# A change to a kernel

A Trainium2 kernel in raw Bass. Each change is traced through the code before it is run; then its result is given, and at the end why.

## The inputs

From the reference program:

~~~python
D_MODEL = 1024
BATCH = 1
SEQ = 256
DEPTH = 2
GRID_W = 64
CTX_LEN = 256
HEAD_DIM = 64
ROPE_THETA = 10000.0
Q_BLOCK = 128
EPS = 1e-6
B_WIDTH = D_MODEL // 4
B_GROUPS = 4
B_GROUP_DIM = B_WIDTH // B_GROUPS
POOL_WINDOWS = (2, 4, 8, 16)
A_WIDTH = D_MODEL - B_WIDTH
A_Q_HEADS = A_WIDTH // HEAD_DIM
A_KV_HEADS = A_Q_HEADS // 3
A_GROUP = A_Q_HEADS // A_KV_HEADS
A_KV_WIDTH = A_KV_HEADS * HEAD_DIM
A_IN_WIDTH = A_WIDTH + 2 * A_KV_WIDTH + B_WIDTH
D_CH = D_MODEL // 4
C_QK_DIM = HEAD_DIM
C_V_DIM = 2 * HEAD_DIM
C_WIDTH = D_MODEL - D_CH
C_HEADS = C_WIDTH // C_V_DIM
CONV_WIDTH = 31
C_IN_WIDTH = 3 * C_WIDTH + 2 * D_CH
FFN_HIDDEN = -(-8 * D_MODEL // (3 * 256)) * 256
ALPHA = (2.0 * DEPTH) ** 0.25
BETA = (8.0 * DEPTH) ** -0.25
F32 = jnp.float32
N_MEM = 256
N_MIXERS = 2
D_MIX = D_MODEL
ML_HEADS = 4
ML_HEAD_DIM = 192
ML_WIDTH = ML_HEADS * ML_HEAD_DIM
ML_CHUNK = 64
RG_WIDTH = 768
RG_BLOCKS = 8
RG_BLOCK_DIM = RG_WIDTH // RG_BLOCKS
RG_CONV = 4
RG_C = 8.0
def setup_inputs(seed=0):
    out = dict(first_inputs(seed))
    for name, value in second_inputs(seed + 1).items():
        if name != "x":
            out[name + "_2"] = value
    return out
def setup_inputs(seed=0):
    import zlib
    import numpy as np
    out = dict(_drawn_inputs(seed))
    spreads = {}
    factors = {'ab_q_gain': 8.0,
     'ab_k_gain': 8.0,
     'ab_pool_scale': 8.0,
     'cd_lambda_q1': 4.581,
     'cd_lambda_k1': 8.0,
     'cd_lambda_q2': 8.0,
     'cd_lambda_k2': 8.0,
     'cd_subln_gain': 8.0,
     'cd_conv_b': 8.0,
     'cd_conv_ln_g': 8.0,
     'cd_conv_ln_b': 8.0,
     'ada_b': 4.349,
     'mlstm_norm_g_2': 8.0,
     'rglru_conv_b_2': 7.358,
     'rglru_b_a_2': 22.698,
     'rglru_b_x_2': 8.0,
     'ln1_b_2': 3.363,
     'peer_w_q_2': 7.512,
     'peer_subkeys_2': 7.503,
     'peer_u_2': 8.0,
     'peer_v_2': 7.542,
     'ln2_b_2': 3.558}
    for name, (base, spread) in spreads.items():
        noise = np.random.default_rng([zlib.crc32(name.encode()), seed]).standard_normal(out[name].shape)
        drawn = base * np.exp(spread * noise) if base else spread * noise
        out[name] = __import__('jax').numpy.asarray(drawn.astype(out[name].dtype))
    for name, factor in factors.items():
        out[name] = (out[name] * factor).astype(out[name].dtype)
    return out
~~~

## The kernel

This version passes the check below. Parts that the changes do not touch are left out, as marked.

~~~python
import math
from contextlib import ExitStack
import numpy as np
import concourse.bass as bass
from concourse import mybir
ALU = mybir.AluOpType
ACT = mybir.ActivationFunctionType
F32 = mybir.dt.float32
F32R = mybir.dt.float32r
BF16 = mybir.dt.bfloat16
U32 = mybir.dt.uint32
AX_X = mybir.AxisListType.X
P = 128
D = 1024
T = 256
KD = D // P
DEPTH = 2
HD = 64
# ... lines 19 to 28 left out
RB = 96
NRB = 8
RG_C = 8.0
MH = 4
# ... lines 33 to 41 left out
CTX, LAT = 0, 1
Q_ORDER = [0, 3, 1, 4, 2, 5, 6, 9, 7, 10, 8, 11]
def const_layout():
    at, off = {}, 0
# ... lines 46 to 48 left out
        at[name] = (off, off + n)
# ... lines 50 to 52 left out
    at, off = {}, 0
# ... lines 54 to 60 left out
        at[name] = (off, off + n)
        off += n
    return at, off
def stage_list():
    s = [("lambda", "va")]
    for l in range(2):
        s += [(f"ada{l}", "pav" if l == 0 else "pv"), (f"modulate{l}", "v"), (f"project{l}", "pav")]
        s += [(f"attend{l}", "pavg" if l == 0 else "pav")]
        s += [("pool", "pv")] if l == 0 else [("subln", "pav"), ("conv", "pav")]
        for n in ((CTX, LAT) if l == 0 else (LAT,)):
# ... lines 71 to 78 stand in the diff
STAGES = stage_list()
def stages_of(engine, before):
    n = 0
    for name, engines in STAGES:
# ... lines 83 to 85 left out
    raise KeyError(before)
FEATURES, TOKENS = "features", "tokens"
PROJECT = {
    0: [(0, 8, 0, 2 * T, FEATURES, P), (8, 2, 0, 2 * T, TOKENS, P), (10, 2, 0, 2 * T, FEATURES, P)],
# ... lines 90 to 99 stand in the diff
HIDDEN = {"ffn": (FH, 2), "peer": (KEYS // 2, 1)}
# ... lines 101 to 109 stand in the diff
    if n:
        return n
    tiles, unit = HIDDEN[tensor.rstrip("01ab")]
    return tiles * (unit + 1)
def first_block(stage):
    total = 0
    for name, tensor, n in WEIGHTS:
        if name == stage:
            return total
        total += blocks_of(tensor, n)
    raise KeyError(stage)
def blocks_in(stage):
    return sum(blocks_of(tensor, n) for name, tensor, n in WEIGHTS if name == stage)
# ... lines 123 to 135 left out
class Chain:
    def __init__(self, eng, sem):
        self.eng, self.sem, self.n = eng, sem, 0
    def __call__(self, ins):
        self.n += 1
        ins.then_inc(self.sem, 1)
        self.eng.wait_ge(self.sem, self.n)
class RingPlace:
    def __init__(self):
        self.at = 0
    def steps(self, eng, n, unit, step, phases=2):
# ... lines 147 to 154 left out
        base = self.at
# ... lines 156 to 168 left out
def program(nc, a, out):
    ctx = ExitStack()
    with ctx:
        def sb(name, shape, dt=F32):
            return ctx.enter_context(nc.sbuf_tensor(name, shape, dt))
        def sem(name):
            return ctx.enter_context(nc.semaphore(name))
        C_AT, C_N = const_layout()
        Q_AT, Q_N = param_layout()
# ... lines 178 to 181 left out
        res = sb("res", [P, KD, T])
        mod = sb("mod", [P, 2, 48, 2])
        cond = sb("cond", [P, 2, KD, 2])
        gate_w = sb("gate_w", [P, KD, 2 * MH])
# ... lines 186 to 189 left out
        arena = sb("arena", [P, 24064])
# ... lines 191 to 193 left out
        ps = ctx.enter_context(nc.psum_tensor("ps", [P, 8, 512], F32))
        wide = ps[:, 0:4, :].rearrange("p b (c n) -> p (b c) n", c=2)
        pair = ps[:, 4:6, :]
        single = ps[:, 6:8, :]
        def const(name, rows=P, lo_row=0):
            lo, hi = C_AT[name]
            return consts[lo_row:lo_row + rows, lo:hi]
        def param(name, i=0, rows=P, n=1):
            lo = Q_AT[name][0] + i
            return params[0:rows, lo:lo + n]
        def part(off, *dims):
            v = arena[:, off:off + int(np.prod(dims))]
            if len(dims) == 2:
                v = v.rearrange("p (a b) -> p a b", a=dims[0])
            elif len(dims) == 3:
                v = v.rearrange("p (a b c) -> p a b c", a=dims[0], b=dims[1])
            return v
        def over(v, n):
            return v.unsqueeze(1).to_broadcast([v.shape[0], n, v.shape[1]])
        PROJ, MIXED, WORK = 0, 13312, 18432
        proj = part(PROJ, 26, 512)
# ... lines 215 to 220 stand in the diff
        conv_in = part(12288, 2, T + 2 * CPAD)
        probs = part(WORK, 2, 2, 512)
        probsT = part(WORK + 2048, 2, 1024)
        diag = part(WORK + 4096, 4, P)
        h2 = part(0, KD, T)
        gate = part(2048, PHASES, T)
        hid = part(2048 + PHASES * T, PHASES, T)
        HALF = KEYS // 2
# ... lines 229 to 234 left out
        at = 2 * GROUP * KEYS
# ... lines 236 to 259 left out
        stage = {e: sem(f"{n}_stages") for e, n in (("p", "tensor"), ("a", "scalar"), ("v", "vector"), ("g", "gpsimd"))}
        loaded = sem("loaded")
        filled = [sem(f"slot{i}_filled") for i in range(R)]
        block_used = sem("block_used")
        mem_loaded, subk_loaded, rg_loaded = sem("mem_loaded"), sem("subkeys_loaded"), sem("rg_loaded")
        tile_out = [sem("even_tile_out"), sem("odd_tile_out")]
# ... lines 266 to 282 left out
        m_cast, m_weight, m_mask, m_score, m_st, m_sum, m_head = (sem(n) for n in (
# ... lines 284 to 298 left out
        def enter(eng, name):
            for e in "pavg":
                n = stages_of(e, name)
                if n:
                    eng.wait_ge(stage[e], n)
        def units_of(l):
            units = []
            if l == 0:
                for s in (CTX, LAT):
                    for n, head in enumerate(Q_ORDER):
                        j, half, kv = n // 2, n % 2, head // 3
                        assert half == kv % 2
                        rows = slice(half * HD, (half + 1) * HD)
# ... lines 312 to 317 left out
            elif l == 1:
                for h in range(6):
                    for t in range(2):
                        units.append(dict(
                            nk=2 * T, diff=True, rows=(0, P),
                            q=[proj[r * HD:(r + 1) * HD, h, t * P:(t + 1) * P] for r in range(2)],
                            k=[proj[r * HD:(r + 1) * HD, 6 + h, :] for r in range(2)],
                            v=lambda c, h=h: proj[:, 12 + h, c * P:(c + 1) * P],
                            out=mixed[:, h, t * P:(t + 1) * P]))
            else:
                for h in range(4):
                    j, half = h // 2, h % 2
                    rows = slice(half * HD, (half + 1) * HD)
# ... lines 331 to 338 stand in the diff
            return ps[:, 2 * (i % 2):2 * (i % 2) + 2, 0:nk]
        def m_tiles(h, first):
            half = slice((h % 2) * HD, (h % 2 + 1) * HD)
            return [(slice(0, P), first + h), (half, first + 4 + h // 2)]
        def rg_tiles():
            return [proj[0:RB, 0:8, T:2 * T], proj[0:RB, 8:16, T:2 * T], proj[0:RB, 16:24, 0:T],
                    proj[0:RB, 16:24, T:2 * T], mixed[0:RB, 0:8, T:2 * T]]
        block = ctx.enter_context(nc.Block())
        @block.sync
        def _(sp):
            for dst, src in ((cond[:, 0, :, :], a["cond"]), (x[:, CTX, :, :], a["ctx"]), (x[:, LAT, :, :], a["x"]),
                             (params[:, :], a["params"]), (consts[:, :], a["consts"]), (gate_w[:, :, :], a["gate_w"])):
                sp.dma_start(dst, src).then_inc(loaded, 16)
            place = RingPlace()
            def fetch(t, i, blk):
                slot, _, seq, _ = blk
                src = t[i, :, :] if isinstance(i, int) else t[bass.ds(i, 1), :, :].rearrange("o p n -> (o p) n")
                if not isinstance(seq, int) or seq >= R:
                    sp.wait_ge(block_used, seq - (R - 1))
# ... lines 358 to 360 left out
            def stream_hidden(w_in, w_out, t0, n, unit):
                def one(i, par, b):
                    for j in range(unit):
                        fetch(w_in, (i + (2 + t0)) * unit + j, b[j])
                    fetch(w_out, i + t0, b[unit])
# ... lines 366 to 376 left out
        def _(pool):
            chain = Chain(pool, chain_g)
            g_ = nc.gpsimd
            def pool_windows():
# ... lines 381 to 385 left out
                for s in range(2):
# ... lines 387 to 393 left out
                    for g, S in enumerate((S2, S4, S8, S16)):
                        rows, n = slice((g % 2) * 64, (g % 2 + 1) * 64), g // 2
                        last = g_.tensor_tensor(pooled[rows, n, :], S[rows, n, 16:16 + T], inv[rows, n, :], ALU.mult)
                    chain(last)
# ... lines 398 to 411 stand in the diff
                def one(it):
                    for b in range(2):
                        at = bass.ds(it * (2 * GROUP) + b * GROUP, GROUP)
                        pool.wait_ge(hot_j_made, it * 2 + (2 * base + b + 1))
                        if not isinstance(it, int) or it + base:
                            pool.wait_ge(g_ready[b], it + base)
                        nc.gpsimd.tensor_tensor(hot_w[:, b, 2], hot_j[:, b],
                                                over(weight3[:, 2, at], HALF),
                                                ALU.mult).then_inc(hot_w_ready[b], 1)
# ... lines 421 to 423 left out
                pool.drain().then_inc(stage["g"], 1)
            def choose(l):
# ... lines 426 to 438 left out
                def products(h):
                    pool.wait_ge(k_place, base + h + 1)
                    for t in range(2):
                        for i in range(2):
                            rows = picked[:, 4 * h + 2 * i + t]
# ... lines 444 to 449 left out
                products(PH - 1)
                pool.drain().then_inc(stage["g"], 1)
            for l in (2, 3):
# ... lines 453 to 461 stand in the diff
            for e in "pav":
                pool.wait_ge(stage[e], stages_of(e, "hidden3b") + 1)
            pool.dma_start(out, x[:, LAT, :, :]).then_inc(stored, 16)
            pool.wait_ge(stored, 16)
        @block.tensor
        def _(pe):
# ... lines 468 to 470 left out
            mm = nc.tensor.matmul
            def leave():
                pe.drain().then_inc(stage["p"], 1)
            def wait_filled(blk):
                slot, turn, _, _ = blk
                pe.wait_ge(filled[slot], (turn + 1) * 16)
            def ada(l):
# ... lines 478 to 489 left out
                def one(n, par, b):
                    for k in range(KD):
                        wait_filled(b[k])
                        for c in range(2):
                            last = mm(ps[0:2, 2 * par + c, :], cond[:, 1, k, :],
                                      ring[:, b[k][0], c * 512:(c + 1) * 512], start=(k == 0), stop=(k == KD - 1))
                        last.then_inc(block_used, 1)
                    if n:
                        turn(n - 1)
# ... lines 499 to 501 left out
            def project(src, runs):
                for _, n, t0, nt, form, width in runs:
                    def one(m, par, b):
                        wait_filled(b[0])
                        if isinstance(m, int):
                            if n_out[par] + m // 2:
                                pe.wait_ge(tile_out[par], n_out[par] + m // 2)
                        else:
                            pe.wait_ge(tile_out[par], m // 2 + n_out[par])
                        w = ring[:, b[0][0], 0:KD * width].rearrange("p (k c) -> p k c", k=KD)
                        if form == FEATURES:
                            for k in range(KD):
                                last = mm(pair[0:width, par, 0:nt], w[:, k, :], src[:, k, t0:t0 + nt],
                                          start=(k == 0), stop=(k == KD - 1))
                        else:
                            for t in range(nt // P):
                                for k in range(KD):
                                    last = mm(pair[:, par, t * P:(t + 1) * P],
                                              src[:, k, t0 + t * P:t0 + (t + 1) * P], w[:, k, :],
                                              start=(k == 0), stop=(k == KD - 1))
                        last.then_inc(block_used, 1)
                    place.steps(pe, n, 1, one)
# ... lines 524 to 530 stand in the diff
                    pe.wait_ge(squared, n_mean[0] + i + 1)
                    if n_mean[0] + i >= 2:
                        pe.wait_ge(normed, n_mean[0] + i - 1)
                    mm(pair[:, i % 2, 0:n], const(ones), work[:, (i % 2) * 512:(i % 2) * 512 + n],
# ... lines 535 to 537 left out
            def project_early(l):
# ... lines 539 to 541 left out
                def product(n, b):
                    _, t0, nt, form = tiles[n]
# ... lines 544 to 556 left out
                    last.then_inc(block_used, 1)
# ... lines 558 to 583 left out
            def attend(l):
# ... lines 585 to 609 left out
                def heads(i):
# ... lines 611 to 615 left out
                    lo, m = u["rows"]
# ... lines 617 to 644 left out
            def out_project(name, tiles):
                enter(pe, name)
                def one(i, par, b):
                    rhs, rows = tiles[i]
                    wait_filled(b[0])
                    last = accumulate(rhs, b[0], rows, i == 0, i == len(tiles) - 1)
                    last.then_inc(block_used, 1)
# ... lines 652 to 666 left out
            def hidden(name, n, unit, opens=True, ends=True):
                enter(pe, name)
                base, w_base = n_hid[0], split_before(name) - first_block(name)
                def go_in(t, ph, blks):
                    if not isinstance(t, int) or t >= PHASES:
                        pe.wait_ge(hid_ready, t + (base - 2))
                    for j, b in enumerate(blks):
# ... lines 674 to 677 left out
                        last.then_inc(block_used, 1)
                def go_out(t, ph, b, first=False, final=False):
# ... lines 680 to 686 left out
                    last.then_inc(block_used, 1)
# ... lines 688 to 709 left out
            def conv_norm():
                enter(pe, "conv")
                for i, src in enumerate((conved, work[:, 512:1024].rearrange("p (k t) -> p k t", k=2))):
                    if i:
                        pe.wait_ge(conv_a, 2)
                    for k in range(2):
                        last = mm(pair[:, i, 0:T], const("mean_256"), src[:, k, :],
                                  start=(k == 0), stop=(k == 1))
# ... lines 718 to 735 stand in the diff
                    if h >= 2:
                        pe.wait_ge(m_weight, 3 * (h - 1))
                    for i, at in enumerate((2304, 2560)):
                        last = mm(pair[:, h % 2, i * T:(i + 1) * T], const("head_rows", MH)[:, h * P:(h + 1) * P],
                                  work[0:MH, at:at + T], start=True, stop=True)
# ... lines 741 to 771 left out
            def mlstm_norm():
# ... lines 773 to 783 left out
            def rglru():
# ... lines 785 to 788 left out
                for g in range(2 * NRB):
                    dst = ps[0:RB, g // 2, (g % 2) * T:(g % 2 + 1) * T]
# ... lines 791 to 793 left out
            def choose(l):
# ... lines 795 to 797 left out
                def query(m, b):
# ... lines 799 to 804 left out
                    last.then_inc(block_used, 1)
# ... lines 806 to 825 left out
            def spread(l, h):
                enter(pe, f"spread{l}{h}")
                base = (2 * (l - 2) + (h == "b")) * (T // (2 * GROUP))
                def one(it):
                    for b in range(2):
                        pe.wait_ge(hot_ready[b], it + (base + 1))
                        pe.wait_ge(hot_w_ready[b], it + (base + 1))
                        if not isinstance(it, int) or it + base:
                            pe.wait_ge(g_kept[b], it + base)
                        for u in range(GROUP):
                            for c in range(3):
                                last = mm(single[:, b, u * HALF:(u + 1) * HALF], hot_i[:, b, :, u],
                                          hot_w[:, b, c, :, u], start=(c == 0), stop=(c == 2))
                        last.then_inc(g_ready[b], 1)
# ... lines 840 to 843 left out
            for l in range(2):
# ... lines 845 to 851 left out
                    conv_norm()
                for n in ((CTX, LAT) if l == 0 else (LAT,)):
                    lo = n * T if l == 0 else 0
                    out_project(f"out{l}{n}", [(mixed[:, k, lo:lo + T], P) for k in range(KD)])
# ... lines 856 to 896 stand in the diff
                for blk in b:
                    part_of(blk)
            place.steps(eng, 2, unit, lambda i, ph, b: parts(b))
            make(0, 0)
            place.steps(eng, 1, unit + 1, lambda i, ph, b: (parts(b), make(1, 1)))
            place.steps(eng, 1, unit + 1, lambda i, ph, b: (parts(b), make(2, 2)))
            def one(i, ph, b):
                parts(b)
                make(i + 3, ph)
            place.steps(eng, n - 4, unit + 1, one, PHASES)
            place.steps(eng, 2, 1, lambda i, ph, b: parts(b))
            make(n - 1, (n - 1) % PHASES)
        @block.scalar
        def _(act):
            place = RingPlace()
            n_unit, n_ln, n_hid, n_sq = [0], [0], [0], [0]
# ... lines 913 to 922 stand in the diff
                    act.wait_ge(block_used, first_block(f"project{l}") + n + 1)
                    f(proj[:, j, 0:nt], pair[:, n % 2, 0:nt], ACT.Copy).then_inc(mixed_out, 1)
                    if l == 0 and n < len(ROPE[0]):
# ... lines 926 to 928 left out
                        f(work[:, (n % 2) * 512:(n % 2 + 1) * 512], proj[:, j, :], ACT.Square).then_inc(squared, 1)
# ... lines 930 to 935 left out
                    if l == 1 and n == GLU - 1:
                        act.wait_ge(mixed_out, len(project_tiles(0)) + GLU)
                        f(glu_gate, proj[:, 20:22, 0:T], ACT.Sigmoid).then_inc(conv_a, 1)
# ... lines 939 to 941 left out
            def root(dst, src, eps):
                f(dst, src, ACT.Sqrt, bias=eps_col[0:dst.shape[0], eps:eps + 1]).then_inc(rooted, 1)
# ... lines 944 to 959 left out
            def attend(l):
# ... lines 961 to 973 left out
                def heads(i):
                    u = units[i]
                    act.wait_ge(o_ready, base + i + 1)
                    lo, m = u["rows"]
                    f(u["out"], single[lo:lo + m, i % 2, 0:P if u["diff"] else 2 * P], ACT.Copy).then_inc(o_out, 1)
# ... lines 979 to 988 left out
            def norm(s, ln, k12, follow=None):
# ... lines 990 to 995 left out
                def high(k):
                    act.wait_ge(ln_x, KD * n_ln[0] + k + 1)
                    if follow == "split":
                        f(x_split[:, 0, k, :], x[:, s, k, :], ACT.Copy).then_inc(x_high, 1)
# ... lines 1000 to 1003 left out
                for k in range(KD):
                    act.wait_ge(ln_scaled, KD * n_ln[0] + k + 1)
                    f(x[:, s, k, :], res[:, k, :], ACT.Identity, bias=param(f"ln{ln}b{k12}", k)).then_inc(ln_x, 1)
# ... lines 1007 to 1011 left out
            def hidden(name, n, unit, func, at, dst, after=None):
                enter(act, name)
                base = n_hid[0]
                def high(b):
                    slot, turn, seq, w = b
                    act.wait_ge(filled[slot], (turn + 1) * 16)
                    act.wait_ge(block_used, seq - (SPLIT - 1))
                    f(w_split[:, w, 0, :], ring[:, slot, :], ACT.Copy).then_inc(w_high, 1)
                def one(t, ph):
                    act.wait_ge(block_used, after_input(name, t, unit))
                    if not isinstance(t, int) or t >= PHASES:
                        act.wait_ge(hid_ready, t + (base - 2))
                    f(dst[:, ph, :], ps[:, 4 + ph, at:at + T], func).then_inc(gate_ready, 1)
# ... lines 1025 to 1029 left out
            def spread(l, h):
                enter(act, f"spread{l}{h}")
                base = (2 * (l - 2) + (h == "b")) * (T // (2 * GROUP))
                with act.Fori(0, T // (2 * GROUP)) as it:
                    for b in range(2):
                        act.wait_ge(g_ready[b], it + (base + 1))
                        f(arena[:, bass.ds(it * 1024 + b * 512, 512)], single[:, b, :], ACT.Copy).then_inc(g_kept[b], 1)
# ... lines 1037 to 1041 left out
            for l in range(2):
# ... lines 1043 to 1049 left out
                if l == 1:
# ... lines 1051 to 1056 left out
                    for k in range(2):
                        act.wait_ge(conv_v, 2)
                        f(mixed[:, 6 + k, 0:T], conved[:, k, :], ACT.Silu,
                          bias=param("conv_bb", k), scale=param("conv_g", k)).then_inc(conv_a, 1)
                    leave()
                for n in ((CTX, LAT) if l == 0 else (LAT,)):
                    enter(act, f"out{l}{n}")
                    norm(n, l, 1, "shift")
# ... lines 1065 to 1076 stand in the diff
                        if h >= 2:
                            act.wait_ge(m_sum, h - 1)
                            act.wait_ge(m_head, h - 1)
                        for c in range(2):
                            at = (2 * (h % 2) + c) * T
                            f(work[:, at:at + T], pair[:, h % 2, 0:T], ACT.Exp, scale=-1.0,
                              bias=cols[:, c * MH + h:c * MH + h + 1]).then_inc(m_weight, 1)
                        f(work[:, 1024 + (h % 2) * T:1024 + (h % 2 + 1) * T], pair[:, h % 2, T:2 * T],
                          ACT.Exp).then_inc(m_weight, 1)
# ... lines 1086 to 1092 left out
                    f(proj[:, 18:24, 0:T], proj[:, 18:24, 0:T], ACT.Sigmoid).then_inc(mn_a, 1)
                    leave()
                else:
# ... lines 1096 to 1098 left out
                    f(cols[0:RB, 16:24], cols[0:RB, 8:16], ACT.Exp, scale=-1.0).then_inc(rg_a, 1)
# ... lines 1100 to 1109 left out
                    for g in range(NRB):
                        f(a_[:, g, :], r[:, g, :], ACT.Exp,
                          scale=cols[0:RB, 24 + g:25 + g])
                        last = f(th[:, g, :], r[:, g, :], ACT.Tanh,
                                 scale=cols[0:RB, 32 + g:33 + g])
                    last.then_inc(rg_a, 1)
                    act.wait_ge(rg_v, 3)
# ... lines 1117 to 1123 stand in the diff
                leave()
                enter(act, f"query{l}")
                for m in range(2 * PH):
                    act.wait_ge(block_used, first_block(f"query{l}") + m + 1)
                    f(proj[:, m, 0:T], pair[:, m % 2, 0:T], ACT.Copy).then_inc(q_kept, 1)
                act.wait_ge(k_shift, l - 1)
                f(top_w, top_w, ACT.Exp).then_inc(k_exp, 1)
                for t in range(2):
                    act.wait_ge(k_turn, 2 * (l - 2) + t + 1)
                    f(chosen[:, :, t * P:(t + 1) * P], ps[:, 4 + t, 0:3 * P].rearrange("p (a b) -> p a b", a=3),
                      ACT.Copy).then_inc(k_keep, 1)
                leave()
                for h in "ab":
                    spread(l, h)
                    hidden(f"hidden{l}{h}", HALF, 1, ACT.Gelu, 0, gelu, (LAT, l, 2) if h == "b" else None)
        @block.vector
        def _(dve):
            chain = Chain(dve, chain_v)
            place = RingPlace()
            n_unit, n_ln, n_follow, n_hid, n_sq, n_root = [0], [0], [0], [0], [0], [0]
# ... lines 1144 to 1153 stand in the diff
                chain(v.reciprocal(t, t))
            def heads_norm(name, tiles, gain, factor):
                enter(dve, name)
                chain(v.tensor_scalar(cols[:, 40:41], gain, factor, None, ALU.mult))
# ... lines 1158 to 1164 left out
            def rotate(l, i):
# ... lines 1166 to 1172 left out
                v.tensor_tensor(t, t, s, ALU.add).then_inc(roped, 1)
# ... lines 1174 to 1208 left out
            def attend(l):
# ... lines 1210 to 1245 left out
            def gated_sum(name, s, l, part_):
                j = 1 if s == CTX else 0
                chain(v.tensor_scalar(res[:, :, :], x[:, s, :, :], ALPHA, None, ALU.mult))
                for k in range(KD):
                    complete(name, k)
                    v.scalar_tensor_tensor(res[:, k, :], wide[:, k, :], mod[:, l, part_ * KD + k, j:j + 1],
                                           res[:, k, :], ALU.mult, ALU.add).then_inc(res_ready, 1)
            def complete(name, k):
                if k < KD - 2:
                    dve.wait_ge(sum_ready, 3 * n_ln[0] + k // 2 + 1)
                else:
                    dve.wait_ge(block_used, first_block(name) + blocks_in(name))
# ... lines 1258 to 1262 left out
            def norm(s, ln, k12, follow=None):
                dve.wait_ge(ln_mean, n_ln[0] + 1)
                for q in range(4):
                    two = res[:, 2 * q:2 * q + 2, :]
                    v.tensor_tensor(two, two, over(pair[:, 0, 0:T], 2), ALU.subtract).then_inc(ln_centred, 1)
# ... lines 1268 to 1288 left out
            def hidden(name, n, unit, make, raw):
                base, w_base = n_hid[0], split_before(name) - first_block(name)
                def low(b):
                    slot, _, seq, w = b
# ... lines 1293 to 1295 left out
                def one(t, ph):
                    dve.wait_ge(gate_ready, t + (base + 1))
                    make(t, ph).then_inc(hid_made, 1)
                    dve.wait_ge(hid_made, t + (base + 1))
                    if not isinstance(t, int) or t >= PHASES:
                        dve.wait_ge(block_used, after_output(name, t - PHASES, unit))
                    v.tensor_copy(h_split[:, ph, 0, :], raw[:, ph, :]).then_inc(hid_high, 1)
                    dve.wait_ge(hid_high, t + (base + 1))
                    v.tensor_tensor(h_split[:, ph, 1, :], raw[:, ph, :], h_split[:, ph, 0, :].bitcast(F32),
                                    ALU.subtract).then_inc(hid_ready, 1)
# ... lines 1306 to 1320 left out
            def conformer():
                enter(dve, "conv")
                dve.wait_ge(conv_p, 1)
                v.tensor_tensor(conved, conved, over(pair[:, 0, 0:T], 2), ALU.subtract).then_inc(conv_v, 1)
# ... lines 1325 to 1327 left out
            def log1p(dst, e, s, s2):
# ... lines 1329 to 1331 left out
                chain(v.tensor_tensor(s2, s, s, ALU.mult))
                chain(v.tensor_scalar(dst, s2, 1.0 / 17, None, ALU.mult))
                for n in range(15, 2, -2):
                    chain(v.scalar_tensor_tensor(dst, dst, 1.0 / n, s2, ALU.add, ALU.mult))
# ... lines 1336 to 1349 stand in the diff
                log1p(lf, e, t1, t2)
                chain(v.tensor_scalar(fg, fg, 0.0, None, ALU.min))
                chain(v.tensor_tensor(lf, fg, lf, ALU.subtract))
                chain(v.tensor_tensor_scan(F, one, lf, 0.0, ALU.mult, ALU.add))
                v.tensor_tensor(g, ig, F, ALU.subtract).then_inc(gates_v, 1)
# ... lines 1355 to 1361 left out
            def mlstm():
                enter(dve, "mlstm")
                def weighted(h):
                    dve.wait_ge(m_score, h + 1)
                    dve.wait_ge(m_mask, 2 * h + 2)
# ... lines 1367 to 1371 left out
                def divided(h):
                    dve.wait_ge(m_sum, h + 1)
                    dve.wait_ge(m_weight, 3 * h + 3)
# ... lines 1375 to 1389 left out
            def mlstm_norm():
# ... lines 1391 to 1403 left out
                dve.wait_ge(mn_a, 2)
                for t in range(6):
                    v.scalar_tensor_tensor(mixed[:, t, 0:T], mixed[:, t, 0:T], param("mnorm", t),
# ... lines 1407 to 1419 stand in the diff
                        w = param("rconv_w", g * RG_CONV + j, RB)
                        if j == 0:
                            last = v.tensor_scalar(xc[:, g, :], xp[:, g, 0:T], w, param("rconv_b", g, RB),
                                                   ALU.mult, ALU.add)
                        else:
                            last = v.scalar_tensor_tensor(xc[:, g, :], xp[:, g, j:j + T], w, xc[:, g, :],
                                                          ALU.mult, ALU.add)
                    if j < RG_CONV - 1:
# ... lines 1428 to 1433 stand in the diff
                chain(v.tensor_tensor(cols[0:RB, 48:56], cols[0:RB, 48:56], cols[0:RB, 72:80], ALU.add))
                v.tensor_scalar(cols[0:RB, 24:32], cols[0:RB, 48:56], -RG_C, None, ALU.mult)
                v.tensor_scalar(cols[0:RB, 32:40], cols[0:RB, 48:56], RG_C, None, ALU.mult).then_inc(rg_v, 1)
# ... lines 1437 to 1525 left out
            def spread(l, h):
                enter(dve, f"spread{l}{h}")
                base = (2 * (l - 2) + (h == "b")) * (T // (2 * GROUP))
                lo = HALF * (h == "b")
                def one(it):
                    for b in range(2):
                        at = bass.ds(it * (2 * GROUP) + b * GROUP, GROUP)
                        if not isinstance(it, int) or it + base:
                            dve.wait_ge(g_ready[b], it + base)
                        v.tensor_tensor(hot_j[:, b], places[:, lo:lo + HALF, :], over(keys[:, 1, at], HALF), ALU.is_equal)\
                            .then_inc(hot_j_made, 1)
                        v.tensor_tensor(hot_i[:, b], places, over(keys[:, 0, at], KEYS), ALU.is_equal)
                        dve.wait_ge(hot_j_made, it * 2 + (2 * base + b + 1))
                        v.tensor_tensor(hot_w[:, b, 0:2], hot_j[:, b].unsqueeze(1).to_broadcast([P, 2, HALF, GROUP]),
                                        weight3[:, 0:2, at].unsqueeze(2).to_broadcast([P, 2, HALF, GROUP]), ALU.mult)\
                            .then_inc(hot_ready[b], 1)
# ... lines 1542 to 1560 left out
            for l in range(2):
                enter(dve, f"ada{l}")
                def rows(n):
                    dve.wait_ge(block_used, first_block(f"ada{l}") + (n + 1) * KD)
                    if n >= 2:
                        dve.wait_ge(ada_turned, 6 * l + n - 1)
                    v.tensor_copy(work[0:2, (n % 2) * D:(n % 2 + 1) * D].rearrange("p (c n) -> p c n", c=2),
                                  ps[0:2, 2 * (n % 2):2 * (n % 2) + 2, :]).then_inc(ada_rows, 1)
# ... lines 1569 to 1598 left out
                for s in ((CTX, LAT) if l == 0 else (LAT,)):
# ... lines 1600 to 1603 left out
                    leave()
                    enter(dve, f"hidden{l}{s}")
                    hidden(f"hidden{l}{s}", FH, 2, swiglu, hid)
                    gated_sum(f"hidden{l}{s}", s, l, 5)
# ... lines 1608 to 1621 stand in the diff
                norm(LAT, l, 1, "split")
                leave()
                choose(l)
# ... lines 1625 to 1635 left out
def constants():
    at, n = const_layout()
    c = np.zeros((P, n), np.float32)
    def put(name, value):
        lo, hi = at[name]
# ... lines 1641 to 1651 left out
    for f in range(P):
        axis, half, i = (f % HD) // 32, (f % 32) // 16, f % 16
# ... lines 1654 to 1663 left out
    for g, w in enumerate(WINDOWS):
        lo, hi = np.clip(pos - w // 2, 0, T), np.clip(pos + (w - 1 - w // 2) + 1, 0, T)
# ... lines 1666 to 1668 left out
    rows = np.zeros((MH, MH, P))
    for h in range(MH):
        rows[h, h] = 1.0
    put("head_rows", rows)
    return c
def columns(v, width=P):
    v = v.reshape(-1, width).T
    return np.concatenate([v, np.zeros((P - width, v.shape[1]), v.dtype)]) if width < P else v
def by_column(w, width=P):
    k, f = w.shape
    return w.reshape(k // P, P, f // width, width).transpose(2, 1, 0, 3).reshape(f // width, P, -1)
def by_row(w, rows=P):
# ... lines 1681 to 1686 left out
def lay_out(i):
    a = {}
    a["consts"] = constants()
    at, n = param_layout()
    prm = np.zeros((P, n), np.float32)
    def put(name, value):
        lo, hi = at[name]
# ... lines 1694 to 1705 left out
    for g in range(4):
        lo = (g % 2) * 64
# ... lines 1708 to 1746 left out
    a["cd_in"] = np.concatenate([w[-GLU:], w[:-GLU]])
    a["cd_out"] = by_row(i["cd_w_out"][0])
    w = i["mlstm_w_in_2"][0]
    W = MH * MDH
    a["ml_in"] = by_column(np.concatenate([w[:, s * W + order] for s in range(4)] + [w[:, 4 * W + 2 * MH:]], axis=1))
    a["gate_w"] = w[:, 4 * W:4 * W + 2 * MH].reshape(KD, P, 2 * MH).transpose(1, 0, 2)
# ... lines 1753 to 1759 stand in the diff
    a["rg_out_q"] = by_row(w[NRB * RB:])
    a["rg_out_r"] = by_row(w[:NRB * RB], RB)
    return {k: np.ascontiguousarray(v) for k, v in a.items()}
def kernel(**inputs):
# ... lines 1764 to 1772 left out
~~~

## The check

Each version is built for the chip and then run in the instruction-level simulator with its race detector on. The run must end, and the outputs must be finite and agree with the reference within bounds. A version can fail by a data race, a semaphore race, a deadlock, NaN or inf, wrong values, a read of memory that it has not written, or a refusal by the build. The simulator fills memory that was never written with NaN and refuses most reads of bytes that still belong to an earlier tile.

## Change 1, to the kernel above

~~~diff
--- before.py
+++ after.py
@@ -71,8 +71,8 @@
             s += [(f"out{l}{n}", "pav"), (f"hidden{l}{n}", "pav")]
     for l in (2, 3):
         s += [(f"project{l}", "pav")]
-        s += [("gates", "pav"), ("mlstm", "pavg"), ("mlstm_norm", "pav")] if l == 2 else [("rglru", "pav")]
-        s += [(f"memory{l}", "pav"), (f"attend{l}", "pav"), (f"out{l}{LAT}", "pav"),
+        s += [("mlstm", "pavg"), ("mlstm_norm", "pav")] if l == 2 else [("rglru", "pav")]
+        s += [(f"attend{l}", "pav"), (f"out{l}{LAT}", "pav"),
               (f"query{l}", "pavg"), (f"tables{l}", "v"), (f"spread{l}a", "pavg"),
               (f"hidden{l}a", "pav"), (f"spread{l}b", "pavg"), (f"hidden{l}b", "pav")]
     return s
@@ -90,10 +90,10 @@
     1: [(18, 4, T, T, FEATURES, P), (0, 6, T, T, FEATURES, P), (6, 6, 0, 2 * T, FEATURES, P),
         (12, 6, 0, 2 * T, TOKENS, P)],
     2: [(0, 12, 0, T, FEATURES, P), (12, 6, 0, T, TOKENS, P), (18, 8, 0, T, FEATURES, P)],
-    3: [(0, 16, 0, T, FEATURES, RB), (24, 2, 0, T, FEATURES, P)],
+    3: [(NRB, NRB, 0, T, FEATURES, RB), (0, NRB, 0, T, FEATURES, RB), (24, 2, 0, T, FEATURES, P)],
 }
 GLU = 4
-PROJECT_MEMORY = [(0, 2, 0, T, FEATURES, P), (2, 2, 0, T, TOKENS, P)]
+PROJECT_MEMORY = [(0, 2, 0, T, FEATURES, P), (0, 2, 0, T, TOKENS, P)]
 ROPE = {0: [(j, T) for j in range(8)], 1: [(j, 0) for j in range(6)] + [(j, T) for j in range(6, 12)]}
 def project_tiles(l):
     return [(first + m, t0, nt, form) for first, n, t0, nt, form, _ in PROJECT[l] for m in range(n)]
@@ -101,9 +101,9 @@
 WEIGHTS = [("ada0", "ada0", 48), ("project0", "ab_in", 12),
            ("out00", "ab_out", 8), ("hidden00", "ffn0", 0), ("out01", "ab_out", 8), ("hidden01", "ffn0", 0),
            ("ada1", "ada1", 48), ("project1", "cd_in", 22), ("out11", "cd_out", 8), ("hidden11", "ffn1", 0),
-           ("project2", "ml_in", 26), ("memory2", "kv0", 4), ("out21", "ml_out", 8), ("query2", "pq0", 16),
+           ("project2", "ml_in", 26), ("project2", "kv0", 4), ("out21", "ml_out", 8), ("query2", "pq0", 16),
            ("hidden2a", "peer0a", 0), ("hidden2b", "peer0b", 0),
-           ("project3", "rg_in_r", 16), ("project3", "rg_in_q", 2), ("memory3", "kv1", 4),
+           ("project3", "rg_in_r", 16), ("project3", "rg_in_q", 2), ("project3", "kv1", 4),
            ("out31", "rg_out_q", 2), ("out31", "rg_out_r", NRB), ("query3", "pq1", 16),
            ("hidden3a", "peer1a", 0), ("hidden3b", "peer1b", 0)]
 def blocks_of(tensor, n):
@@ -215,6 +215,8 @@
         mixed = part(MIXED, 10, 512)
         hT = part(MIXED, KD, 2 * T)
         work = part(WORK, 5632)
+        MEM_K, MEM_V = PROJ + 24 * 512, MIXED + 8 * 512
+        mem_k, mem_v = part(MEM_K, 2, 512), part(MEM_V, 2, 512)
         windows = part(6144, 10 * (T + 32) + 4 * T)
         glu_gate = part(11264, 2, T)
         conved = part(11776, 2, T)
@@ -331,8 +333,8 @@
                     units.append(dict(
                         nk=T, diff=False, rows=(half * HD, HD),
                         q=[proj[rows, 24 + j, r * P:(r + 1) * P] for r in range(2)],
-                        k=[proj[rows, j, 0:T]] * 2,
-                        v=lambda c, j=j, half=half: proj[:, 2 + j, c * P + half * HD:c * P + (half + 1) * HD],
+                        k=[mem_k[rows, j, T:2 * T]] * 2,
+                        v=lambda c, j=j, half=half: mem_v[:, j, T + c * P + half * HD:T + c * P + (half + 1) * HD],
                         out=mixed[rows, (6 if l == 2 else 8) + j, 0:T]))
             return units
         def scores_at(i, nk):
@@ -398,14 +400,15 @@
                     chain(g_.tensor_tensor(pooled, pooled, U[:, :, 16:16 + T], ALU.subtract))
                 pool.drain().then_inc(stage["g"], 1)
             pool_windows()
-            enter(pool, "mlstm")
-            for h in range(MH):
-                for c in range(2):
-                    pool.wait_ge(m_weight, 3 * h + c + 1)
-                    w = work[:, (2 * (h % 2) + c) * T:(2 * (h % 2) + c + 1) * T]
-                    nc.gpsimd.affine_select(out=w, in_=w, compare_op=ALU.is_ge, fill=0.0, base=-P * c,
-                                            pattern=[[1, T]], channel_multiplier=-1).then_inc(m_mask, 1)
-            pool.drain().then_inc(stage["g"], 1)
+            def causal():
+                enter(pool, "mlstm")
+                for h in range(MH):
+                    for c in range(2):
+                        pool.wait_ge(m_weight, 3 * h + c + 1)
+                        w = work[:, (2 * (h % 2) + c) * T:(2 * (h % 2) + c + 1) * T]
+                        nc.gpsimd.affine_select(out=w, in_=w, compare_op=ALU.is_ge, fill=0.0, base=-P * c,
+                                                pattern=[[1, T]], channel_multiplier=-1).then_inc(m_mask, 1)
+                pool.drain().then_inc(stage["g"], 1)
             def rows_of_j(l, h):
                 enter(pool, f"spread{l}{h}")
                 base = (2 * (l - 2) + (h == "b")) * (T // (2 * GROUP))
@@ -453,9 +456,11 @@
                 if l == 3:
                     enter(pool, "project3")
                     pool.dma_start(work[0:RB, 2560:2560 + 2 * NRB * RB], a["rg_w"]).then_inc(rg_loaded, 16)
-                enter(pool, f"memory{l}")
+                enter(pool, f"project{l}")
                 pool.dma_start(res[:, :, :], a["mem"]).then_inc(mem_loaded, 16)
                 pool.dma_start(subk[:, :, :], a[f"subk{l - 2}"]).then_inc(subk_loaded, 16)
+                if l == 2:
+                    causal()
                 choose(l)
                 for h in "ab":
                     rows_of_j(l, h)
@@ -524,7 +529,6 @@
                     n_tiles[0] += n
                     n_out[0] += (n + 1) // 2
                     n_out[1] += n // 2
-                leave()
             def means(name, ones, n, tiles):
                 enter(pe, name)
                 for i in range(tiles):
@@ -718,18 +722,17 @@
                     last.then_inc(conv_p, 1)
                 leave()
             def gates():
-                enter(pe, "gates")
                 for g in range(2):
                     for k in range(KD):
-                        last = mm(pair[0:MH, g, 0:T], gate_w[:, k, g * MH:(g + 1) * MH], x[:, LAT, k, :],
+                        last = mm(ps[0:MH, g, 0:T], gate_w[:, k, g * MH:(g + 1) * MH], x[:, LAT, k, :],
                                   start=(k == 0), stop=(k == KD - 1))
                 last.then_inc(gates_p, 1)
+            def gate_columns():
                 pe.wait_ge(gates_v, 2)
                 for c in range(2):
                     last = mm(single[:, 0, c * MH:(c + 1) * MH], work[0:MH, 2048 + c * P:2048 + (c + 1) * P],
                               const("ident", MH)[:, 0:MH], start=True, stop=True)
                 last.then_inc(gates_p, 1)
-                leave()
             def mlstm():
                 enter(pe, "mlstm")
                 def spread_rows(h):
@@ -856,41 +859,27 @@
                     hidden(f"hidden{l}{n}", FH, 2)
             for l in (2, 3):
                 enter(pe, f"project{l}")
-                project(x[:, LAT, :, :], PROJECT[l])
                 if l == 2:
                     gates()
+                project(x[:, LAT, :, :], PROJECT[l])
+                pe.wait_ge(mem_loaded, 16 * (l - 1))
+                project(res, PROJECT_MEMORY)
+                if l == 2:
+                    gate_columns()
+                leave()
+                if l == 2:
                     mlstm()
                     mlstm_norm()
                     tiles = [(mixed[:, k, 0:T], P) for k in range(KD)]
                 else:
                     rglru()
                     tiles = [(mixed[:, k, 0:T], P) for k in (8, 9)] + [(mixed[0:RB, k, 0:T], RB) for k in range(NRB)]
-                enter(pe, f"memory{l}")
-                pe.wait_ge(mem_loaded, 16 * (l - 1))
-                project(res, PROJECT_MEMORY)
                 attend(l)
                 out_project(f"out{l}{LAT}", tiles)
                 choose(l)
                 for h in "ab":
                     spread(l, h)
                     hidden(f"hidden{l}{h}", HALF, 1, opens=(h == "a"), ends=(h == "b"))
-        def copy_tiles(eng, par, copy, name, runs):
-            done = first_block(name)
-            for first, n, _, nt, _, width in runs:
-                mine = (n + 1 - par) // 2
-                def one(i):
-                    eng.wait_ge(block_used, 2 * i + (done + par + 1))
-                    at = PROJ + (first + 2 * i + par) * 512
-                    dst = arena[0:width, at:at + nt] if isinstance(i, int) else \
-                        arena[0:width, bass.ds(i * 1024 + (PROJ + (first + par) * 512), nt)]
-                    copy(dst, pair[0:width, par, 0:nt]).then_inc(tile_out[par], 1)
-                if mine > 2:
-                    with eng.Fori(0, mine) as it:
-                        one(it)
-                else:
-                    for i in range(mine):
-                        one(i)
-                done += n
         def hidden_steps(eng, place, name, n, unit, part_of, make):
             place.at = first_block(name)
             def parts(b):
@@ -913,10 +902,26 @@
             f = nc.scalar.activation
             def leave():
                 act.drain().then_inc(stage["a"], 1)
-            def project(name, runs):
-                enter(act, name)
-                copy_tiles(act, 0, lambda o, i: f(o, i, ACT.Copy), name, runs)
-                leave()
+            def project(name, runs, at, done):
+                done += first_block(name)
+                for first, n, _, nt, _, width in runs:
+                    def one(i):
+                        for par in range(2):
+                            act.wait_ge(block_used, 2 * i + (done + par + 1))
+                            lo = at + (first + par) * 512
+                            dst = arena[0:width, lo + i * 1024:lo + i * 1024 + nt] if isinstance(i, int) else \
+                                arena[0:width, bass.ds(i * 1024 + lo, nt)]
+                            f(dst, pair[0:width, par, 0:nt], ACT.Copy).then_inc(tile_out[par], 1)
+                    if n > 2:
+                        with act.Fori(0, n // 2) as it:
+                            one(it)
+                    else:
+                        one(0)
+                    done += n
+            def memory(l):
+                n = sum(run[1] for run in PROJECT[l])
+                project(f"project{l}", PROJECT_MEMORY[0:1], MEM_K + T, n)
+                project(f"project{l}", PROJECT_MEMORY[1:2], MEM_V + T, n + 2)
             def project_early(l):
                 enter(act, f"project{l}")
                 for n, (j, _, nt, _) in enumerate(project_tiles(l)):
@@ -1065,12 +1070,14 @@
                     leave()
                     hidden(f"hidden{l}{n}", FH, 2, ACT.Silu, T, gate, (n, l, 2))
             for l in (2, 3):
-                project(f"project{l}", PROJECT[l])
+                enter(act, f"project{l}")
                 if l == 2:
-                    enter(act, "gates")
                     act.wait_ge(gates_v, 1)
                     f(work[0:MH, 768:1024], work[0:MH, 512:768], ACT.Exp, scale=-1.0).then_inc(gates_a, 1)
-                    leave()
+                project(f"project{l}", PROJECT[l], PROJ, 0)
+                memory(l)
+                leave()
+                if l == 2:
                     enter(act, "mlstm")
                     for h in range(MH):
                         act.wait_ge(m_cast, h + 1)
@@ -1117,7 +1124,6 @@
                     f(r, r, ACT.Sqrt).then_inc(rooted, 1)
                     f(proj[0:RB, 0:NRB, 0:T], proj[0:RB, 0:NRB, 0:T], ACT.Gelu).then_inc(rg_a, 1)
                     leave()
-                project(f"memory{l}", PROJECT_MEMORY)
                 attend(l)
                 enter(act, f"out{l}{LAT}")
                 norm(LAT, l, 1, "split")
@@ -1144,10 +1150,6 @@
             v = nc.vector
             def leave():
                 dve.drain().then_inc(stage["v"], 1)
-            def project(name, runs):
-                enter(dve, name)
-                copy_tiles(dve, 1, v.tensor_copy, name, runs)
-                leave()
             def inverse_root(t):
                 n_root[0] += 1
                 dve.wait_ge(rooted, n_root[0])
@@ -1336,14 +1338,14 @@
                 chain(v.scalar_tensor_tensor(dst, dst, 1.0, s, ALU.add, ALU.mult))
                 chain(v.tensor_scalar(dst, dst, 2.0, None, ALU.mult))
             def gates():
-                enter(dve, "gates")
+                enter(dve, "project2")
                 def row(i):
                     return work[0:MH, i * T:(i + 1) * T]
                 ig, fg, nf, e, F, t1, t2, lf, g, mx, fl, one = (row(i) for i in range(12))
                 dve.wait_ge(gates_p, 1)
-                v.tensor_scalar(ig, pair[0:MH, 0, 0:T], param("i_bias", 0, MH), None, ALU.add)
+                v.tensor_scalar(ig, ps[0:MH, 0, 0:T], param("i_bias", 0, MH), None, ALU.add)
                 v.memset(one, 1.0)
-                chain(v.tensor_scalar(fg, pair[0:MH, 1, 0:T], param("f_bias", 0, MH), None, ALU.add))
+                chain(v.tensor_scalar(fg, ps[0:MH, 1, 0:T], param("f_bias", 0, MH), None, ALU.add))
                 chain(v.tensor_scalar(nf, fg, -1.0, None, ALU.mult))
                 v.tensor_tensor(nf, nf, fg, ALU.max).then_inc(gates_v, 1)
                 dve.wait_ge(gates_a, 1)
@@ -1407,13 +1409,16 @@
                                            proj[:, 18 + t, 0:T], ALU.mult, ALU.mult)
                 leave()
             def rglru():
-                enter(dve, "rglru")
+                enter(dve, "project3")
                 W = T + RG_CONV - 1
                 xp = work[0:RB, 0:NRB * W].rearrange("p (g t) -> p g t", g=NRB)
                 xc, r, i_, a_, th = rg_tiles()
                 chain(v.tensor_scalar(cols[0:RB, 8:16], param("r_lam", 0, RB, NRB), -1.0, None, ALU.mult))
                 chain(v.tensor_tensor(cols[0:RB, 8:16], cols[0:RB, 8:16], param("r_lam", 0, RB, NRB), ALU.max))
                 v.memset(xp[:, :, 0:RG_CONV - 1], 0.0)
+                n = (sum(run[1] for run in PROJECT[2] + PROJECT_MEMORY) + NRB) // 2
+                for par in range(2):
+                    dve.wait_ge(tile_out[par], n)
                 chain(v.tensor_copy(xp[:, :, RG_CONV - 1:W], proj[0:RB, 8:16, 0:T]))
                 for j in range(RG_CONV):
                     for g in range(NRB):
@@ -1428,6 +1433,8 @@
                         chain(last)
                 last.then_inc(rg_v, 1)
                 dve.wait_ge(rg_v, 1)
+                leave()
+                enter(dve, "rglru")
                 dve.wait_ge(rg_a, 1)
                 log1p(cols[0:RB, 48:56], cols[0:RB, 16:24], cols[0:RB, 56:64], cols[0:RB, 64:72])
                 chain(v.tensor_scalar(cols[0:RB, 72:80], param("r_lam", 0, RB, NRB), -1.0, 0.0, ALU.mult, ALU.max))
@@ -1608,14 +1615,12 @@
                     norm(s, l, 2)
                     leave()
             for l in (2, 3):
-                project(f"project{l}", PROJECT[l])
                 if l == 2:
                     gates()
                     mlstm()
                     mlstm_norm()
                 else:
                     rglru()
-                project(f"memory{l}", PROJECT_MEMORY)
                 attend(l)
                 enter(dve, f"out{l}{LAT}")
                 plain_sum(f"out{l}{LAT}")
@@ -1753,7 +1758,8 @@
     w = i["w_out_2"][0]
     a["ml_out"] = by_row(np.concatenate([w[order], w[W:]]))
     w = i["rglru_w_in_2"][0]
-    a["rg_in_r"] = by_column(w[:, :2 * NRB * RB], RB)
+    r = by_column(w[:, :2 * NRB * RB], RB)
+    a["rg_in_r"] = np.concatenate([r[NRB:], r[:NRB]])
     a["rg_in_q"] = by_column(w[:, 2 * NRB * RB:])
     a["rg_w"] = np.concatenate([i["rglru_w_a_2"][0], i["rglru_w_x_2"][0]]).transpose(1, 0, 2).reshape(RB, -1)
     w = i["w_out_2"][1]
~~~

### Trace

1. The hunks in order.
- `stage_list`: drops `gates` and `memory{l}`.
- `PROJECT[3]`: splits 16 tiles into 8..15, then 0..7. `PROJECT_MEMORY`: both runs start at 0.
- `WEIGHTS`: the kv entries join `project2` and `project3`.
- `mem_k`, `mem_v`: new arena views, also used by the units of `l` 2 and 3.
- Pool: `causal()` becomes a function after the `mem` and `subk` DMAs, which now enter at `project{l}`.
- PE: `gates` moves to banks 0 and 1 ahead of `project`. The memory projection and `gate_columns` (bank 6) follow, then one `leave`.
- ACT: copies both parities and increments both `tile_out` semaphores.
- DVE: loses its copies. `gates` enters `project2`; `rglru` starts inside `project3` and waits `tile_out` >= n before it copies proj 8..15.
- Host: swaps the halves of `rg_in_r`.

2. Stage counts. `enter` needs one `leave` per engine per listed stage.
- `project2`: PE leaves after `gate_columns`, ACT after `memory(l)`. DVE leaves at the end of `gates`, in the unprinted tail that previously had to close stage `gates`.
- `project3`: PE and ACT leave as above, and DVE uses the added `leave()` before `enter(dve, "rglru")`. The tail of `rglru` closes its own stage.
- Pool leaves once for `mlstm`, inside `causal`, called only for `l == 2`. The totals agree with the list.

3. Arena bytes of the new views, in columns.
- PROJ 0..13312, MIXED 13312..18432, WORK from 18432.
- `MEM_K` = 12288. With +T, tiles 0 and 1 sit at 12544..12800 and 13056..13312, the upper halves of proj tiles 24 and 25.
- `MEM_V` = 13312 + 4096 = 17408. Its tiles sit at 17664..17920 and 18176..18432, the upper halves of mixed tiles 8 and 9, ending exactly at WORK.
- Queries use `proj[rows, 24 + j, 0:256]` and outputs use `0:T`. Both are lower halves.

4. Does anything overwrite K or V before `attend`? `rg_tiles()` uses upper halves of proj 0..23 and mixed 0..7, and proj 16..23 at 0:T; none touches 24, 25 or mixed 8, 9. The printed `mlstm_norm` writes `mixed[:, t, 0:T]` for t below 6. The sigmoid covers proj 18..23. Parts of `mlstm` are left out, so their scratch cannot be checked; the printed addresses are in `work`.

5. Do the ACT destinations match the reads? `project(..., PROJECT_MEMORY[0:1], MEM_K + T, n)` has first 0, n 2, so it calls `one(0)`: par 0 writes at `at`, par 1 at `at + 512`. `mem_k[rows, j, T:2 * T]` reads those. For V, token block c lies at `pair[:, par, c*P:(c+1)*P]`; the reader uses `T + c * P + half * HD`. The old expression had the same inner offset.

6. `block_used` arithmetic. For `l = 2`, n = 12 + 6 + 8 = 26. K waits for first + 26 + 1 and +2, V for first + 28 + 1 and +2. `WEIGHTS` has 26 then 4. For `l = 3`, n = 8 + 8 + 2 = 18 against 16 + 2. Within a run of 12, ACT's Fori has 6 trips: i = 0 waits done+1, +2; i = 3 waits done+7, +8; i = 5 waits done+11, +12. PE increments once per tile on its last matmul, and matmuls complete in program order.

7. PSUM reuse in `pair`. PE at tile m waits `tile_out[par] >= n_out[par] + m // 2`. For m = 2 that is one copy of tile 0; for m = 11, five copies of odd tiles, so tile 9 is out. At a new run's m = 0 it waits for `n_out[par]`, all earlier tiles of that parity. The memory runs use the same counters. Each bank is therefore read before it is rewritten, and only ACT increments either semaphore.

8. Could the project2 stage deadlock? PE issues the gate matmuls first and increments `gates_p` to 1. DVE waits for 1, makes `nf`, then increments `gates_v` to 1. ACT waits for that, does Exp and increments `gates_a`, then starts copying. PE may stop at m = 2 until ACT copies, and ACT depends only on the already issued gate product. DVE proceeds to `gates_v` 2, PE later reaches `gate_columns`, and `gates_p` 2 frees DVE's tail. No cycle appears.

9. PSUM conflict between gates and project? DVE reads `ps[0:MH, 0]` and `[.., 1]`, banks 0 and 1, after the increment on the final gate matmul. PE then writes banks 4 and 5, and ACT reads those. `gate_columns` writes bank 6, which nobody else touches in the stage. The Trainium skill's PSUM page makes collisions a matter of bank and quadrant, so these overlaps are clean. Earlier users of banks 0 to 3 belong to the previous stage, closed by `enter`.

10. Work rows during project2: DVE's 12 rows span work 0..3072; ACT's Exp touches 512..1024 between `gates_v` and `gates_a`. ACT's copies end at 18432. No overlap.

11. Pool DMA of `mem` into `res`, now at `project{l}`. The previous users of `res`, the sums and norms, end before that stage. PE waits `mem_loaded` >= 16 or 32, the full count per DMA; the two loads cannot be in flight together. The next printed writer of `res` is the output stage, past PE's `leave`. `subk` is loaded earlier too. Its allocation is in left-out lines, so overlap with `mlstm` or `rglru` scratch cannot be decided.

12. `causal` after the DMAs: Pool waits `m_weight` values of ACT in `mlstm`; the DMAs need nothing from it. `choose(2)` still follows `causal`. Order is sound.

13. DVE in `project3`. n = (26 + 4 + 8) // 2 = 19. After project2 each `tile_out` holds 13 + 2 = 15; the first run of 8 adds 4 each, giving 19 for both. The first run is proj 8..15, just what `proj[0:RB, 8:16, 0:T]` reads.

14. Concurrent writes there: `xp` covers work 0..2072, while the `rg_w` DMA starts at 2560. DVE writes `xc` in proj 0..7, T:2T; ACT writes proj 0..7 and 24..25 at 0:T, plus K and V. Disjoint. `rg_v` reaches 1 before the `leave`, so later waits on 1 are met. ACT's Exp of `cols` 8:16 belongs to `rglru`, entered after DVE's `leave`, so it sees finished columns.

15. Weights for layer 3: `np.concatenate([r[NRB:], r[:NRB]])` sends file blocks 0..7 from original tiles 8..15. Runs `(NRB, NRB)` then `(0, NRB)` store them at 8..15 and 0..7. The content of each proj tile is unchanged. The ring's `steps` body is left out; runs of 8 and 2 already occurred in the old kernel, and parity restarts per run on both PE and ACT with even lengths.

16. Operand rules: ACT reads PSUM and writes fp32 SBUF from partition 0, with dynamic column offsets of a kind already used. DVE takes one PSUM input. Gate outputs are 256 fp32 within a bank.

17. Weighing: no printed line yields a fault. The riskiest access is DVE's early read of proj 8..15, closed by `dve.wait_ge(tile_out[par], n)` with n = 19. What remains is left-out scratch in `mlstm` and the place of `subk`. The forecast is that the version passes.

Verdict before the run: it passes the check (chance of passing: 82 in 100).

### Result

The version passed the check.

## Why change 1 passed

A near version deadlocked:

~~~text
DeadlockException: Deadlock detected!
simulate(): machine quiescent with 10 timeline(s) still parked — deadlock:
  Core 0: PE waits for PL, PL waits for PE.
  The program has branches, so an instruction said to be still to come may never run.
  Core 0: PE is stuck at I-6822 (EventSemaphore, just before kernel.py:516): mem_loaded (Sem112) is 0 and must be >= 16. PL I-1550 (DMACopy, kernel.py:459) would add 16, but comes 13 instructions after I-1528, where PL is stuck; 1 more instruction would add to it.
[cut]
~~~

From that version to this one:

~~~diff
--- before.py
+++ after.py
@@ -401,12 +401,13 @@
                 pool.drain().then_inc(stage["g"], 1)
             pool_windows()
-            enter(pool, "mlstm")
-            for h in range(MH):
-                for c in range(2):
-                    pool.wait_ge(m_weight, 3 * h + c + 1)
-                    w = work[:, (2 * (h % 2) + c) * T:(2 * (h % 2) + c + 1) * T]
-                    nc.gpsimd.affine_select(out=w, in_=w, compare_op=ALU.is_ge, fill=0.0, base=-P * c,
-                                            pattern=[[1, T]], channel_multiplier=-1).then_inc(m_mask, 1)
-            pool.drain().then_inc(stage["g"], 1)
+            def causal():
+                enter(pool, "mlstm")
+                for h in range(MH):
+                    for c in range(2):
+                        pool.wait_ge(m_weight, 3 * h + c + 1)
+                        w = work[:, (2 * (h % 2) + c) * T:(2 * (h % 2) + c + 1) * T]
+                        nc.gpsimd.affine_select(out=w, in_=w, compare_op=ALU.is_ge, fill=0.0, base=-P * c,
+                                                pattern=[[1, T]], channel_multiplier=-1).then_inc(m_mask, 1)
+                pool.drain().then_inc(stage["g"], 1)
             def rows_of_j(l, h):
                 enter(pool, f"spread{l}{h}")
@@ -459,4 +460,6 @@
                 pool.dma_start(res[:, :, :], a["mem"]).then_inc(mem_loaded, 16)
                 pool.dma_start(subk[:, :, :], a[f"subk{l - 2}"]).then_inc(subk_loaded, 16)
+                if l == 2:
+                    causal()
                 choose(l)
                 for h in "ab":
~~~

The place where it could most easily break is the new Pool order. PE now waits inside `project2`, before its `leave()`: `pe.wait_ge(mem_loaded, 16 * (l - 1))`, which is 16 for `l == 2`. The increment comes from Pool's `pool.dma_start(res[:, :, :], a["mem"]).then_inc(mem_loaded, 16)`. Pool must issue that DMA without needing PE to have finished `project2`. `enter(pool, f"project{l}")` asks only for earlier stages, and `if l == 2: causal()` follows both DMAs.

`causal` starts with `enter(pool, "mlstm")`, which waits for PE's stage count including `project2`. In the near version that code stood in line ahead of the loop holding the DMA. PE then waited for the load and Pool for PE's `leave()`. The message shows this: `mem_loaded (Sem112) is 0 and must be >= 16`, and Pool I-1550 would add 16 but comes 13 instructions after I-1528, where Pool is stuck. It says only that PL waits for PE and does not name the semaphore at I-1528. In the printed Pool code, the first wait ahead of the DMA that needs PE's `leave()` of `project2` is the stage wait of `enter(pool, "mlstm")`, and moving that code behind the DMA is the whole of the repair.

In the kernel before the change the old order was safe, because PE waited for `mem_loaded` only after `mlstm_norm()` and `enter(pe, f"memory{l}")`. The deciding rule, that a queue's later instruction cannot pass its blocked wait, is shown by the message.

The trace in hindsight. The forecast was right. Steps 11 and 12 decide it: the load enters at `project{l}`, and "the DMAs need nothing from it" places `causal` safely behind. The closure is thin. Step 12 cites only `m_weight` and leaves out that `enter(pool, "mlstm")` needs PE's `project2` leave; step 8's cycle search omits Pool; and step 17 ranks the early read of proj 8..15 as riskiest. One clause goes too far: step 9 says of bank 6 "which nobody else touches in the stage". `gate_columns` writes its result there and step 8 has `gates_p` 2 free DVE's tail, so the left-out tail of `gates` likely reads that bank in the same stage; the wait on `gates_p`, not an absence of readers, would keep it safe. Recounted: `tile_out` 15, then 19; K and V end at 13312 and 18432. Steps 2, 4, 9, 11 and 15 rest on left-out lines (the tail of `gates`, scratch in `mlstm`, the place of `subk`, the ring's `steps`), as does step 14 on ACT's entry to `rglru`. The pass settles these doubts for the simulator only; no run on a chip is shown.

To carry over. When a wait moves ahead of an engine's stage signal, find the instruction that satisfies it and check that every wait before it on its own queue, stage entries included, can be met without that signal.
